# A change to a kernel

A Trainium2 kernel in Tile for eight cores. Each change is traced through the code before it is run; then its result is given, and at the end why.

## The inputs

From the reference program:

~~~python
D_MODEL = 2048
BATCH = 1
SEQ = 256
DEPTH = 1
CHUNK = 64
N_META = 16
LEAD_PAD = CHUNK - N_META
Q_BLOCK = 128
MIX_WIDTH = D_MODEL
RET_WIDTH = MIX_WIDTH // 2
MLA_WIDTH = MIX_WIDTH - RET_WIDTH
RET_HEADS = 8
RET_HEAD_DIM = RET_WIDTH // RET_HEADS
MLA_HEADS = 8
MLA_V_DIM = MLA_WIDTH // MLA_HEADS
MLA_NOPE_DIM = 128
MLA_ROPE_DIM = 64
Q_LORA = 512
KV_LORA = 256
MLA_QK_DIM = MLA_NOPE_DIM + MLA_ROPE_DIM
D_FF = 4 * D_MODEL
ROPE_BASE = 10000.0
EPS = 1e-6
IN_SIZES = [RET_WIDTH, RET_WIDTH, RET_WIDTH, RET_WIDTH, Q_LORA, KV_LORA, MLA_ROPE_DIM]
IN_WIDTH = int(sum(IN_SIZES))
IN_SPLITS = [int(v) for v in np.cumsum(IN_SIZES)[:-1]]
kernel_name = "hymba_retention_mla_streaming_block"
_drawn_inputs = setup_float32
def setup_float32(seed: int = 0) -> dict:
    key = jax.random.key(0)
    ks = jax.random.split(key, 16)
    f32 = jnp.float32
    def w(k, shape, fan_in):
        return jax.random.normal(k, shape, f32) * (fan_in ** -0.5)
    def gain(k, shape):
        return 1.0 + 0.02 * jax.random.normal(k, shape, f32)
    return {
        "x": jax.random.normal(ks[0], (BATCH, SEQ, D_MODEL), f32),
        "meta_tokens": jax.random.normal(ks[1], (N_META, D_MODEL), f32),
        "norm_mix_g": gain(ks[2], (DEPTH, D_MODEL)),
        "w_in": w(ks[3], (DEPTH, D_MODEL, IN_WIDTH), D_MODEL),
        "ret_out_g": gain(ks[4], (DEPTH, RET_WIDTH)),
        "q_norm_g": gain(ks[5], (DEPTH, Q_LORA)),
        "w_uq": w(ks[6], (DEPTH, Q_LORA, MLA_HEADS * MLA_QK_DIM), Q_LORA),
        "kv_norm_g": gain(ks[7], (DEPTH, KV_LORA)),
        "w_uk": w(ks[8], (DEPTH, KV_LORA, MLA_HEADS * MLA_NOPE_DIM), KV_LORA),
        "w_uv": w(ks[9], (DEPTH, KV_LORA, MLA_HEADS * MLA_V_DIM), KV_LORA),
        "mla_out_g": gain(ks[10], (DEPTH, MLA_WIDTH)),
        "w_o": w(ks[11], (DEPTH, MIX_WIDTH, D_MODEL), MIX_WIDTH),
        "norm_mlp_g": gain(ks[12], (DEPTH, D_MODEL)),
        "w_up": w(ks[13], (DEPTH, D_MODEL, D_FF), D_MODEL),
        "w_down": w(ks[14], (DEPTH, D_FF, D_MODEL), D_FF),
        "final_norm_g": gain(ks[15], (D_MODEL,)),
    }
def setup_float32(seed=0):
    import zlib
    import numpy as np
    out = dict(_drawn_inputs(seed))
    spreads = {}
    factors = {'ret_out_g': 8.0,
     'q_norm_g': 4.841,
     'kv_norm_g': 3.386,
     'mla_out_g': 4.997,
     'norm_mlp_g': 3.66,
     'final_norm_g': 2.751}
    for name, (base, spread) in spreads.items():
        noise = np.random.default_rng([zlib.crc32(name.encode()), seed]).standard_normal(out[name].shape)
        drawn = base * np.exp(spread * noise) if base else spread * noise
        out[name] = __import__('jax').numpy.asarray(drawn.astype(out[name].dtype))
    for name, factor in factors.items():
        out[name] = (out[name] * factor).astype(out[name].dtype)
    return out
def setup_inputs():
    return {k: jnp.asarray(v).astype(jnp.bfloat16) for k, v in setup_float32(0).items()}
~~~

## The kernel

This version passes the check below. Parts that the changes do not touch are left out, as marked.

~~~python
import numpy as np
import ml_dtypes
import concourse.bass as bass
from concourse import mybir
from concourse.replica_groups import get_hbm_peer
BF = mybir.dt.bfloat16
F32 = mybir.dt.float32
ACT = mybir.ActivationFunctionType
ALU = mybir.AluOpType
AX = mybir.AxisListType
EPS = 1e-6
SCALE = 192 ** -0.5
NEG = -3.0e38
ALL8 = ("core_a", "core_b", "hbm")
GROUPS = [list(range(8))]
def input_shard_spec():
    return {
        "x": (None, ALL8, None),
        "meta_tokens": (ALL8, None),
        "q_norm_g": (None, ALL8),
        "kv_norm_g": (None, ALL8),
        "ret_out_g": (None, ALL8),
# ... lines 23 to 31 left out
class _Table:
    def __init__(self):
        self.cols, self.parts, self.at = {}, [], 0
    def add(self, name, arr):
        a = np.zeros((128, arr.shape[1]), np.float32)
        a[: arr.shape[0]] = arr
        self.cols[name] = (self.at, arr.shape[1])
        self.at += arr.shape[1]
        self.parts.append(a)
    def array(self):
        return np.concatenate(self.parts, 1).astype(ml_dtypes.bfloat16)
# ... lines 43 to 61 left out
    end = _Table()
    pos = np.arange(272, dtype=np.float64)
    def rope(dim):
        inv = 1.0 / (10000.0 ** (np.arange(0, dim, 2, dtype=np.float64) / dim))
        ang = pos[None, :] * inv[:, None]
        c, s = np.cos(ang), np.sin(ang)
        return np.concatenate([c, c], 0), np.concatenate([s, -s], 0)
# ... lines 69 to 80 left out
    for T in range(2):
# ... lines 82 to 99 left out
def kernel(tc, ins, outs):
    nc = tc.nc
    out = outs[0]
    early, late, end, mask_np, dec_np, dem_np = _tables()
# ... lines 104 to 109 left out
    V, S, P = nc.vector, nc.scalar, nc.tensor
    SYNC = mybir.DependencyInfo(mybir.DependencyClass.Sync, mybir.DependencyReason.DATA)
    def gate(dma, inst):
        tc.add_manual_dep(dma.ins, inst.ins.name, SYNC, reason="load behind the exchange")
    with tc.sbuf_pool(name="sb", bufs=1) as sb, tc.psum_pool(name="ps", bufs=7) as pp, tc.psum_pool(name="pw", bufs=1) as pw, tc.manual_schedule():
        cnt = [0]
        def ps(dt=F32):
            cnt[0] += 1
            n = 512 if dt == F32 else 1024
            return pp.tile([128, n], dt, name=f"ps{cnt[0]}", tag="b")
        def st(shape, dt, name, **kw):
            return sb.tile(shape, dt, name=name, **kw)
# ... lines 122 to 125 left out
        te = st([128, early.at], BF, "te")
        nc.sync.dma_start(out=xr[:], in_=ins["x"][0].rearrange("t (q f) -> (t q) f", q=4))
        S.dma_start(out=te[:], in_=early_d[:, :])
        nc.gpsimd.dma_start(out=xmr[:], in_=ins["meta_tokens"].rearrange("t (q f) -> (t q) f", q=4))
        nc.gpsimd.dma_start(out=grow[:], in_=ins["norm_mix_g"][0, :].rearrange("(k p) -> k p", p=128))
        tl = st([128, late.at], BF, "tl")
        S.dma_start(out=tl[:], in_=late_d[:, :])
        S.preload_act_table_set("natural_log_exp_and_others")
        nc.gpsimd.memset(grow2[:], 1.0)
        pid = nc.sync.partition_id()
        w_in = ins["w_in"]
        def ld_in(t, c0, n, k0=0, k1=16):
            return nc.sync.dma_start(out=t, in_=w_in[0, k0 * 128 : k1 * 128, bass.ds(c0, n)].rearrange("(k p) c -> p k c", p=128))
        wlat = st([128, 16, 104], BF, "wlat")
        ld_in(wlat[:, :, 0:64], pid * 64 + 4096, 64)
        ld_in(wlat[:, :, 64:96], pid * 32 + 4608, 32)
        ld_in(wlat[:, :, 96:104], pid * 8 + 4864, 8)
        nc.sync.dma_start(out=grow2[0:1, 0:64], in_=ins["q_norm_g"][:, :])
        nc.sync.dma_start(out=grow2[0:1, 64:96], in_=ins["kv_norm_g"][:, :])
        nc.sync.dma_start(out=grow2[1:2, :], in_=ins["ret_out_g"][:, :])
        nc.sync.dma_start(out=grow2[2:3, :], in_=ins["mla_out_g"][:, :])
        nc.sync.dma_start(out=grow2[3:5, :], in_=ins["norm_mlp_g"][0, :].rearrange("(k p) -> k p", p=128))
        uk = st([128, 2, 128], BF, "uk")
        nc.sync.dma_start(out=uk[:], in_=ins["w_uk"][0].rearrange("(q t) c -> q t c", t=2))
        tn = st([128, end.at], BF, "tn")
        kro = st([66, 272], BF, "kro")
        qro = st([66, 256], BF, "qro")
        nc.sync.dma_start(out=kro[64:66, :], in_=mask_d[:, 0:272])
        nc.sync.dma_start(out=qro[64:66, :], in_=mask_d[:, 272:528])
        def tab(name, rows=128, a=0, n=None):
            src, t = next((d, t) for d, t in ((early, te), (late, tl), (end, tn)) if name in d.cols)
            c0, w = src.cols[name]
            n = w if n is None else n
            return t[0:rows, c0 + a : c0 + a + n]
# ... lines 160 to 172 left out
        wps = pw.tile([128, 512], F32, name="wps")
        def warm(n, cols=256):
            for _ in range(n):
                P.matmul(wps[:, 0:cols], lhsT=wsrc[:, 0:128], rhs=wsrc[:, 0:cols], start=True, stop=True)
        uA = [st([128, 8, n, 34], BF, f"uA{h}") for h, n in enumerate((8, 4, 4))]
        xres = st([128, 8, 2, 32], BF, "xres")
        cqT = st([128, 4, 272], BF, "cqT")
        ckT = st([128, 2, 272], BF, "ckT")
        krT = st([64, 272], BF, "krT")
        ssl = st([16, 272], BF, "ssl")
        qb = st([128, 272], BF, "qb")
        kb = st([128, 272], BF, "kb")
        retA = [st([128, 8, 128], BF, f"retA{T}") for T in range(2)]
        mlaA = st([128, 8, 256], BF, "mlaA")
        ssA = st([8, 256], BF, "ssA")
        hA = [[st([128, 8, 128], BF, f"hA{T}{t}") for t in range(2)] for T in range(2)]
        hres = [st([128, 256], BF, f"hres{T}") for T in range(2)]
        recv = [[[st([128, 256], BF, f"recv{T}_{q}_{h}") for h in range(2)] for q in range(4)] for T in range(2)]
        fin = [[st([128, 2, 256], BF, f"fin{T}_{b}") for b in range(4)] for T in range(2)]
        shared = [*uA, xres, cqT, ckT, krT, ssl, qb, kb, *retA, mlaA, ssA, *hA[0], *hA[1], *hres, *(h for T in recv for q in T for h in q), *fin[0], *fin[1]]
        with tc.collective(replica_groups=GROUPS, shared_outs=[t[:] for t in shared], sems=48) as cc:
            sems = list(cc.sems)
            def send(*pairs):
                sem = sems.pop()
                inc = 0
                for dst, src, k in pairs:
                    inc += cc.remote_dma_broadcast_einops(dst, src, remote_sem=sem, **k)
                cc.wait_inc(sem, inc, acquire=[d for d, _, _ in pairs])
                return cc.last_trigger
            ALL = dict(repeat="R p f -> S p R f")
            A2A = dict(rearrange="R (S p) f -> S (R p) f")
            ssx = st([128, 1], F32, "ssx")
            ssxm = st([8, 1], F32, "ssxm")
            junk = st([128, 512], BF, "junk")
            V.scalar_tensor_tensor(junk[:], xr[:], 1.0, xr[:], op0=ALU.mult, op1=ALU.mult, accum_out=ssx[:])
            junkm = st([8, 512], BF, "junkm")
            S.activation(junkm[:], xmr[:], ACT.Square, accum_out=ssxm[:])
            warm(8)
            tpx = [ps(BF), ps(BF)]
            def turn_x(h):
                for c in range(2):
                    sl = slice(h * 256 + c * 128, h * 256 + c * 128 + 128)
                    P.transpose(tpx[h][:, c * 136 : c * 136 + 128], xr[:, sl], ident)
                    P.transpose(tpx[h][:, c * 136 + 128 : c * 136 + 136], xmr[:, sl], ident[0:8, 0:8])
# ... lines 217 to 220 left out
            rp = ps()
            P.matmul(rp[:, 0:34], lhsT=onesf[:], rhs=dgx[:, 0:34], start=True, stop=False)
            P.matmul(rp[:, 0:34], lhsT=onesf[0:8, :], rhs=dgx[0:8, 34:68], start=False, stop=True)
            gp = ps(BF)
            P.transpose(gp[:, 0:16], grow[:], ident[0:16, 0:16])
# ... lines 226 to 233 left out
            def gain_x(h):
                src = tpx[h][:, 0:272].rearrange("p (c j q) -> p c q j", c=2, q=4)
                V.tensor_mul(ug[h][:], src, gcq[:, 2 * h : 2 * h + 2].unsqueeze(3).to_broadcast([128, 2, 4, 34]))
            gain_x(0)
            xraw = st([128, 16, 32], BF, "xraw")
            for h in range(2):
                src = tpx[h][:, 0:272].rearrange("p (c j q) -> p c q j", c=2, q=4)
                S.copy(xraw[:].rearrange("p (q c) j -> p c q j", c=4)[:, 2 * h : 2 * h + 2], src[:, :, :, 0:32])
            up_ = [st([128, n, 34], BF, f"up{h}") for h, n in enumerate((8, 4, 4))]
            for h, (src, n) in enumerate(((ug[0][:], 8), (ug[1][:, 0:1], 4), (ug[1][:, 1:2], 4))):
                gu = V.tensor_mul(up_[h][:], src.rearrange("p c q j -> p (c q) j"), rep[:].unsqueeze(1).to_broadcast([128, n, 34]))
                send((uA[h][:].rearrange("p r k j -> p r (k j)"), up_[h][:].rearrange("p k j -> p (k j)"), ALL))
                if h == 0:
                    gain_x(1)
            def u_of(k, a, b, n):
                q, c = k // 4, k % 4
                h, kk = (0, c * 4 + q) if c < 2 else (c - 1, q)
                return uA[h][:, a:b, kk, 0:n]
            wX = st([128, 16, 256], BF, "wX")
            x0 = pid * 128 + (pid % 2) * 896
            uq = st([128, 4, 192], BF, "uq")
            uv = st([128, 2, 128], BF, "uv")
            gate(ld_in(wX[:, 0:4, :], x0, 256, 0, 4), gu)
            nc.sync.dma_start(out=uq[:], in_=ins["w_uq"][0].rearrange("(q t) c -> q t c", t=4))
            ld_in(wX[:, 4:8, :], x0, 256, 4, 8)
            nc.sync.dma_start(out=uv[:], in_=ins["w_uv"][0].rearrange("(q t) c -> q t c", t=2))
            wv = st([128, 16, 128], BF, "wv")
            wg = st([128, 16, 128], BF, "wg")
            cent = st([128, 128], BF, "cent")
            V.tensor_scalar(cent[:], ident, -1.0 / 128, None, ALU.add)
            def proj(p, w, m, k0, k1, n=34, by_piece=False):
                for i in range(k0, k1):
                    k = (i % 4) * 4 + i // 4 if by_piece else i
                    P.matmul(p[0:m, 0 : 8 * n], lhsT=w[:, k, :], rhs=u_of(k, 0, 8, n), start=(i == 0), stop=(i == 15))
            def halves(p, m):
                v = p[0:m, 0:272].rearrange("p (r j) -> p r j", r=8)
                return v[:, :, 0:32], v[:, :, 32:34]
            def tok3(t, m):
                return t[0:m, 16:272].rearrange("p (r j) -> p r j", r=8), t[0:m, 0:16].rearrange("p (r j) -> p r j", r=8)
            gp2 = ps(BF)
            gc2 = st([128, 5], F32, "gc2")
            warm(11)
            P.transpose(gp2[:, 0:5], grow2[:], ident[0:5, 0:5])
            V.tensor_copy(gc2[:], gp2[:, 0:5])
            warm(4)
            pl = ps()
            proj(pl, wlat, 104, 0, 16, by_piece=True)
# ... lines 281 to 289 left out
            )
            warm(5)
            sql = st([104, 8, 34], BF, "sql")
            S.activation(sql[:].rearrange("p r j -> p (r j)"), pl[0:104, 0:272], ACT.Square)
            pX = [ps(), ps()]
            def proj_x(k0, k1):
                for k in range(k0, k1):
                    for h in range(2):
                        P.matmul(pX[h][:, 0:272], lhsT=wX[:, k, h * 128 : h * 128 + 128], rhs=u_of(k, 0, 8, 34), start=(k == 0), stop=(k == 15))
            proj_x(0, 3)
            psl = ps()
            P.matmul(psl[0:2, 16:272], lhsT=tab("latind", 104), rhs=sql[:, :, 0:32], start=True, stop=True)
            gpsl = P.matmul(psl[0:2, 0:16], lhsT=tab("latind", 104), rhs=sql[:, :, 32:34], start=True, stop=True)
            sslp = st([2, 272], BF, "sslp")
            gss = V.tensor_copy(sslp[:], psl[0:2, 0:272])
            send((ssl[:], sslp[:], dict(repeat="R p f -> S (R p) f")))
            gate(ld_in(wX[:, 8:12, :], x0, 256, 8, 12), gpsl)
            ld_in(wX[:, 12:16, :], x0, 256, 12, 16)
            ld_in(wv[:, 0:8, :], pid * 128 + 2048, 128, 0, 8)
            ld_in(wv[:, 8:16, :], pid * 128 + 2048, 128, 8, 16)
            dec = st([128, 384], BF, "dec")
            dem = st([16, 256], BF, "dem")
            nc.sync.dma_start(out=dem[:], in_=dem_d[bass.ds(pid, 1), :, :].rearrange("o p c -> (o p) c"))
            nc.sync.dma_start(out=dec[:], in_=dec_d[bass.ds(pid, 1), :, :].rearrange("o p c -> (o p) c"))
            ld_in(wg[:, 0:8, :], pid * 128 + 3072, 128, 0, 8)
            wo = st([128, 16, 256], BF, "wo")
            wo_d = ins["w_o"][0].rearrange("(k p) c -> p k c", p=128)
            proj_x(3, 8)
            def rope(o, x, n, a, cname, sname, rows):
                name = f"{o.tensor.name}_{cname}"
                t1 = st([rows, n], BF, name + "_t1")
                t2 = st([rows, n], BF, name + "_t2")
                h = rows // 2
                V.tensor_mul(t1[:], x, tab(cname, rows, a, n))
                sin = tab(sname, rows, a, n)
                V.tensor_mul(t2[0:h, :], x[h:rows, :], sin[h:rows, :])
                V.tensor_mul(t2[h:rows, :], x[0:h, :], sin[0:h, :])
                V.tensor_add(o, t1[:], t2[:])
            pkn = ps()
            for t in range(2):
                P.matmul(pkn[:, 0:272], lhsT=uk[:, t, :], rhs=ckT[:, t, :], start=(t == 0), stop=(t == 1))
            pvv = ps()
            for i, (a, m) in enumerate(((16, 128), (144, 128), (0, 16))):
                for t in range(2):
                    P.matmul(pvv[0:m, i * 128 : i * 128 + 128], lhsT=ckT[:, t, a : a + m], rhs=uv[:, t, :], start=(t == 0), stop=(t == 1))
# ... lines 335 to 362 left out
            def score(T):
                nk = 144 if T == 0 else 272
                tok = slice(T * 128, T * 128 + 128)
                sc = ps()
                P.matmul(sc[:, 0:nk], lhsT=qn[:, tok], rhs=kn[:, 0:nk], start=True, stop=False)
                P.matmul(sc[:, 0:nk], lhsT=qro[:, tok], rhs=kro[:, 0:nk], start=False, stop=True)
                return sc
            NK = (144, 272)
            sc = [score(0), score(1)]
            xs = [st([128, 272], BF, f"xs{h}") for h in range(2)]
            for h in range(2):
                (ox, om_), (ix, im_) = tok3(xs[h], 128), halves(pX[h], 128)
                S.copy(ox, ix)
                gxs = S.copy(om_, im_)
            mx = [st([128, 1], F32, f"mx{T}") for T in range(2)]
            nb = [st([128, 1], F32, f"nb{T}") for T in range(2)]
# ... lines 379 to 381 left out
            for T in range(2):
                V.reduce_max(mx[T][:], sc[T][:, 0 : NK[T]], axis=AX.X)
                V.tensor_scalar(nb[T][:], mx[T][:], rq[:, T : T + 1], -1.0, ALU.mult, ALU.mult)
                S.activation(pe[T][:], sc[T][:, 0 : NK[T]], ACT.Exp, bias=nb[T][:], scale=rq[:, T : T + 1], accum_out=sm[T][:])
            wup = [st([128, 16, 256], BF, f"wup{c}") for c in range(4)]
            def ld_up(c, t, r0=0, r1=8):
                src = ins["w_up"][0, :, c * 256 : c * 256 + 256].rearrange("(r t p) c -> p r t c", t=2, p=128)
                return nc.sync.dma_start(out=wup[c][:].rearrange("p (r t) c -> p r t c", t=2)[:, r0:r1, t, :], in_=src[:, r0:r1, t, :])
            gate(ld_in(wg[:, 8:16, :], pid * 128 + 3072, 128, 8, 16), gxs)
            nc.sync.dma_start(out=wo[:, 8:16, :], in_=wo_d[:, 8:16, :])
            ld_up(0, 0, 0, 4)
            sem = sems.pop()
            for arm in tc.SwitchCoreId([mybir.EngineType.Pool], n=128):
                peer = get_hbm_peer(arm.pa)
                for h in range(2):
                    to = (arm.pa.pnc, arm.pa.rid) if h == arm % 2 else (peer.peer_pid, peer.peer_routing_id)
                    cc.remote_dma((qb, kb)[arm % 2][:], xs[h][:], remote_sem=sem, pid=to[0], routing_id=to[1], dma_engine_mask=peer.peer_dma_mask)
            cc.wait_inc(sem, 32, acquire=[qb[:], kb[:]])
            send((xres[:].rearrange("p r t j -> p r (t j)"), xraw[:].rearrange("p k j -> p (k j)"), dict(rearrange="R p (S f) -> S p R f")))
            for T in range(2):
                V.reciprocal(sm[T][:], sm[T][:])
                V.scalar_tensor_tensor(pn[T][:], pe[T][:], sm[T][:], rkv[:, 0 : NK[T]], op0=ALU.mult, op1=ALU.mult)
            ptx0 = st([128, 256], BF, "ptx0")
            ptx1 = st([128, 128], BF, "ptx1")
            ptm = st([16, 256], BF, "ptm")
            def turn(T, eng):
                tok = slice(T * 128, T * 128 + 128)
                tp = ps(BF)
                P.transpose(tp[:, 128:256], pn[T][:, 16:144], ident)
                P.transpose(tp[0:16, 0:128], pn[T][:, 0:16], ident)
                if T:
                    P.transpose(tp[:, 256:384], pn[T][:, 144:272], ident)
                eng(ptx0[:, tok], tp[:, 128:256])
                eng(ptm[:, tok], tp[0:16, 0:128])
                if T:
                    eng(ptx1[:], tp[:, 256:384])
            qr = st([128, 256], BF, "qr")
            pv = ps()
            proj(pv, wv, 128, 0, 12)
            turn(0, S.copy)
            proj(pv, wv, 128, 12, 16)
            vs = st([128, 272], BF, "vs")
            vx, vm_ = halves(pv, 128)
            ox, om_ = tok3(vs, 128)
            S.copy(ox, vx)
            S.copy(om_, vm_)
            turn(1, S.copy)
            pg = [ps(), ps()]
            def gate_proj(T, k0, k1):
                for k in range(k0, k1):
                    P.matmul(pg[T][:, 0:128], lhsT=wg[:, k, :], rhs=u_of(k, 4 * T, 4 * T + 4, 32), start=(k == 0), stop=(k == 15))
            gate_proj(0, 0, 8)
            om = ps()
            P.matmul(om[:, 0:256], lhsT=vm[:, 0, :], rhs=ptx0[:], start=True, stop=False)
            P.matmul(om[:, 0:256], lhsT=vm[0:16, 2, :], rhs=ptm[:], start=False, stop=False)
            P.matmul(om[:, 128:256], lhsT=vm[:, 1, :], rhs=ptx1[:], start=False, stop=True)
            kr = st([128, 272], BF, "kr")
            rope(qr[:], qb[:, 16:272], 256, 16, "cosr", "sinr", 128)
            rope(kr[:], kb[:], 272, 0, "cosr", "sinr", 128)
            mlap = st([128, 256], BF, "mlap")
            gm = S.activation(mlap[:], om[:, 0:256], ACT.Copy, scale=gc2[:, 2:3])
            send((mlaA[:], mlap[:], ALL))
            sqm = st([128, 256], BF, "sqm")
            S.activation(sqm[:], om[:, 0:256], ACT.Square)
            s0 = ps()
            P.matmul(s0[:, 0:256], lhsT=kr[:, 16:144], rhs=qr[:], start=True, stop=True)
            P.matmul(s0[:, 256:384], lhsT=kr[:, 144:272], rhs=qr[:, 128:256], start=True, stop=True)
            s1 = ps()
            P.matmul(s1[0:16, 0:256], lhsT=kr[:, 0:16], rhs=qr[:], start=True, stop=True)
            sx = st([128, 384], BF, "sx")
            V.tensor_mul(sx[:], s0[:, 0:384], dec[:, 0:384])
            sxm = st([16, 256], BF, "sxm")
            V.tensor_mul(sxm[:], s1[0:16, 0:256], dem[:])
            pvc = [ps(), ps()]
            for i, (a, m) in enumerate(((16, 128), (0, 16), (144, 128))):
                P.matmul(pvc[i // 2][0:m, i % 2 * 128 : i % 2 * 128 + 128], lhsT=vs[:, a : a + m], rhs=cent[:], start=True, stop=True)
            vc = st([128, 3, 128], BF, "vc")
            S.copy(vc[:, 0, :], pvc[0][:, 0:128])
            S.copy(vc[0:16, 1, :], pvc[0][0:16, 128:256])
            S.copy(vc[:, 2, :], pvc[1][:, 0:128])
            gate_proj(0, 8, 12)
            psm = ps()
            P.matmul(psm[0:1, 0:256], lhsT=onesb[:, 0:1], rhs=sqm[:], start=True, stop=True)
            ssm = st([1, 256], BF, "ssm")
            gsm = S.copy(ssm[:], psm[0:1, 0:256])
            send((ssA[:], ssm[:], dict(repeat="R p f -> S (R p) f")))
            gate(ld_up(0, 0, 4, 8), gm)
            gate(nc.sync.dma_start(out=wo[:, 0:8, :], in_=wo_d[:, 0:8, :]), gsm)
            po = [ps(), ps()]
            tok = [slice(0, 128), slice(128, 256)]
            sqo, pvar, ro, gcl, sig, ww, gh = {}, {}, {}, {}, {}, {}, {}
            def ret_out(T):
                P.matmul(po[T][:, 0:128], lhsT=vc[:, 0, :], rhs=sx[:, tok[T]], start=True, stop=False)
                P.matmul(po[T][:, 0:128], lhsT=vc[0:16, 1, :], rhs=sxm[:, tok[T]], start=False, stop=(T == 0))
                if T:
                    P.matmul(po[T][:, 0:128], lhsT=vc[:, 2, :], rhs=sx[:, 256:384], start=False, stop=True)
            def ret_sq(T):
                sqo[T] = st([128, 128], BF, f"sqo{T}")
                S.activation(sqo[T][:], po[T][:, 0:128], ACT.Square)
            def ret_var(T):
                pvar[T] = ps()
                P.matmul(pvar[T][:, 0:128], lhsT=avgb[:], rhs=sqo[T][:], start=True, stop=True)
                if T == 0:
                    ret_ln(0)
            def ret_ln(T):
                ro[T] = st([128, 128], F32, f"ro{T}")
                S.activation(ro[T][:], pvar[T][:, 0:128], ACT.Ln, bias=epst[:])
            def silu_clamp(T):
                gcl[T] = st([128, 128], F32, f"gcl{T}")
                V.tensor_scalar(gcl[T][:], pg[T][:, 0:128], -40.0, None, ALU.max)
            def silu_exp(T):
                sig[T] = st([128, 128], F32, f"sig{T}")
                S.activation(sig[T][:], gcl[T][:], ACT.Exp, scale=-1.0)
            def silu_log(T):
                S.activation(sig[T][:], sig[T][:], ACT.Ln, bias=onesf[:, 0:1])
            def ret_w(T):
                ww[T] = st([128, 128], F32, f"w{T}")
                V.scalar_tensor_tensor(ww[T][:], gcl[T][:], gc2[:, 1:2], po[T][:, 0:128], op0=ALU.mult, op1=ALU.mult)
            def ret_rs(T):
                ll = st([128, 128], F32, f"ll{T}")
                V.scalar_tensor_tensor(ll[:], ro[T][:], 0.5, sig[T][:], op0=ALU.mult, op1=ALU.add)
                S.activation(ro[T][:], ll[:], ACT.Exp, scale=-1.0)
            def ret_send(T):
                retp = st([128, 128], BF, f"retp{T}")
                g = V.tensor_mul(retp[:], ww[T][:], ro[T][:])
                send((retA[T][:], retp[:], ALL))
                return g
# ... lines 509 to 512 left out
            def mla_proj(T, t):
                p = pm[T, t] = ps()
                for r in range(8):
                    P.matmul(p[:, 0:128], lhsT=wo[:, 8 + r, t * 128 : t * 128 + 128], rhs=mlaA[:, r, tok[T]], start=(r == 0), stop=(r == 7))
            def mla_rows(T, t):
                m_ = mt[T][t]
                V.tensor_mul(m_[:], pm[T, t][:, 0:128], repm[:, tok[T]])
                mv = m_[:].rearrange("p (r j) -> p r j", r=4)
                V.tensor_add(mv, mv, xres[:, 4 * T : 4 * T + 4, t, :])
                S.activation(mg[T][t][:], m_[:], ACT.Copy, scale=gc2[:, 3 + t : 4 + t])
            def ret_proj(T, t):
                p = pr[T, t] = ps()
                for r in range(8):
                    P.matmul(p[:, 0:128], lhsT=wo[:, r, t * 128 : t * 128 + 128], rhs=retA[T][:, r, :], start=(r == 0), stop=(r == 7))
            def h_send(T, t):
                hg = st([128, 128], BF, f"hg{T}{t}")
                gh[T, t] = V.scalar_tensor_tensor(hg[:], pr[T, t][:, 0:128], gc2[:, 3 + t : 4 + t], mg[T][t][:], op0=ALU.mult, op1=ALU.add)
                send((hA[T][t][:], hg[:], ALL))
# ... lines 531 to 563 left out
            g_ret1 = ret_send(1)
            warm(3)
            mla_rows(1, 0)
            for t in range(2):
# ... lines 568 to 571 left out
                ret_proj(1, t)
                h_send(1, t)
            hb = st([128, 2, 256], BF, "hb")
            for T in range(2):
                for t in range(2):
                    V.tensor_add(hb[:, t, tok[T]], pr[T, t][:, 0:128], mt[T][t][:])
            ld_up(0, 1, 0, 4)
            gate(ld_up(0, 1, 4, 8), g_ret0)
            ld_up(1, 0, 0, 4)
            gate(ld_up(1, 0, 4, 8), gh[1, 0])
            ld_up(1, 1)
            nc.sync.dma_start(out=tn[:], in_=end_d[:, :])
            gfin = st([128, 256], BF, "gfin")
            nc.sync.dma_start(out=gfin[:], in_=ins["final_norm_g"][:].rearrange("(b f) -> b f", f=256).unsqueeze(1).to_broadcast([8, 16, 256]))
            for c in (2, 3):
                for h in range(2):
                    ld_up(c, h)
            act = st([128, 8, 256], BF, "act")
            def up(fs, T):
                pp_ = [ps() for _ in fs]
                for t in range(2):
                    for f, p in zip(fs, pp_):
                        for r in range(8):
                            P.matmul(p[:, 0:128], lhsT=wup[f // 2][:, r * 2 + t, (f % 2) * 128 : (f % 2) * 128 + 128], rhs=hA[T][t][:, r, :], start=(t == 0 and r == 0), stop=(t == 1 and r == 7))
                for f, p in zip(fs, pp_):
                    r_ = st([128, 128], F32, f"relu{f}{T}", tag="relu", bufs=2)
                    S.activation(r_[:], p[:, 0:128], ACT.Relu)
                    V.scalar_tensor_tensor(act[:, f, T * 128 : T * 128 + 128], p[:, 0:128], 0.0, r_[:], op0=ALU.max, op1=ALU.mult)
            r2 = []
            bsf = st([128, 128], F32, "bsf")
            shs, hq1 = [], []
            identf = st([128, 128], F32, "identf")
            def square_stats():
                V.tensor_copy(bsf[:], tab("bsum"))
                V.tensor_copy(identf[:], ident)
                for T in range(2):
                    sh = st([128, 1], F32, f"sh{T}")
                    S.activation(junk[:, 0:256], hres[T][:], ACT.Square, accum_out=sh[:])
                    shs.append(sh)
            def finish_stats():
                for T in range(2):
                    sh = shs[T]
                    p1 = ps()
                    P.matmul(p1[:, 0:1], lhsT=bsf[:], rhs=sh[:], start=True, stop=True)
                    r_ = st([128, 1], F32, f"r2{T}")
                    ms = st([128, 1], F32, f"ms{T}")
                    V.tensor_scalar(ms[:], p1[:, 0:1], 1.0 / 2048, EPS, ALU.mult, ALU.add)
                    V.reciprocal(r_[:], ms[:])
                    r2.append(r_)
                    if T:
                        hq = st([128, 256], F32, "hq1")
                        V.tensor_scalar_mul(hq[:], hres[T][:], ms[:])
                        hq1.append(hq)
            up((0, 1), 0)
            for T in range(2):
                tp2 = ps(BF)
                for t in range(2):
                    P.transpose(tp2[:, t * 128 : t * 128 + 128], hb[:, t, T * 128 : T * 128 + 128], ident)
                hs = st([128, 256], BF, f"hs{T}")
                ghs = V.tensor_copy(hs[:], tp2[:, 0:256])
                send((hres[T][:], hs[:], A2A))
            wdn = []
            wdn_d = ins["w_down"][0].rearrange("(f p) c -> p f c", p=128)
            for q in range(4):
                t = st([128, 8, 512], BF, f"wdn{q}", tag=f"a{q}")
                nc.sync.dma_start(out=t[:], in_=wdn_d[:, :, q * 512 : q * 512 + 512])
                wdn.append(t)
            up((0, 1), 1)
            for T in range(2):
                up((2, 3), T)
            for c in range(2, 4):
                for T in range(2):
                    up((2 * c,), T)
                    up((2 * c + 1,), T)
            def down_mm(p, T, q, cs, f0=0, f1=8):
                for f in range(f0, f1):
                    P.matmul(p, lhsT=act[:, f, T * 128 : T * 128 + 128], rhs=wdn[q][:, f, cs], start=(f == 0), stop=(f == 7))
            g_part = [None]
            def part_of(T, q, h, src):
                part = st([128, 256], BF, f"part{T}_{q}_{h}", tag=f"part{h}", bufs=3)
                g_part[0] = S.copy(part[:], src)
                return recv[T][q][h][:], part[:], A2A
            def down(T, q, between=None):
                p = ps()
                down_mm(p[:], T, q, slice(0, 512), 0, 5)
                if between:
                    between()
                down_mm(p[:], T, q, slice(0, 512), 5, 8)
                send(*(part_of(T, q, h, p[:, 256 * h : 256 * h + 256]) for h in range(2)))
            def down_last(T, q):
                for h in range(2):
                    p = ps()
                    down_mm(p[:, 0:256], T, q, slice(256 * h, 256 * h + 256))
                    send(part_of(T, q, h, p[:, 0:256]))
            def finish_sum(T, py, q0, q1, first):
                for q in range(q0, q1):
                    o = py[32 * q : 32 * q + 32, 0:256]
                    P.matmul(o, lhsT=tab("sela"), rhs=recv[T][q][0][:], start=first, stop=False)
                    P.matmul(o, lhsT=tab("selb"), rhs=recv[T][q][1][:], start=False, stop=True)
            def finish_rs(T, sy):
                p1 = ps()
                P.matmul(p1[:, 0:1], lhsT=bsf[:], rhs=sy[:], start=True, stop=True)
                rf = st([128, 1], F32, f"rf{T}")
                S.activation(rf[:], p1[:, 0:1], ACT.Ln, bias=epst[:], scale=1.0 / 2048)
                S.activation(rf[:], rf[:], ACT.Exp, scale=-0.5)
                return rf
            def finish_out(T, yo):
                for b in range(4):
                    send((fin[T][b][:], yo[32 * b : 32 * b + 32, :], dict(repeat="R (b j) f -> S (R j) b f", sizes=dict(b=2))))
            def finish_store(T, behind=None):
                for b in range(4):
                    d = nc.sync.dma_start(out=out[0, T * 128 : T * 128 + 128, b * 512 : b * 512 + 512], in_=fin[T][b][:].rearrange("p b f -> p (b f)"))
                    if behind is not None:
                        gate(d, behind)
            down(0, 0)
            square_stats()
# ... lines 688 to 692 left out
            down(1, 1)
            py0 = ps()
            finish_sum(0, py0, 0, 4, True)
            y0 = st([128, 256], F32, "y0")
            sy0 = st([128, 1], F32, "sy0")
            yo0 = st([128, 256], BF, "yo0")
            V.scalar_tensor_tensor(y0[:], py0[:, 0:256], r2[0][:], hres[0][:], op0=ALU.mult, op1=ALU.add)
            S.activation(junk[:, 0:256], y0[:], ACT.Square, accum_out=sy0[:])
            def finish0():
                rf = finish_rs(0, sy0)
                V.scalar_tensor_tensor(yo0[:], y0[:], rf[:], gfin[:], op0=ALU.mult, op1=ALU.mult)
                finish_out(0, yo0)
            down(1, 2, finish0)
            down_last(1, 3)
            finish_store(0, g_part[0])
            py1 = ps()
            P.matmul(py1[:, 0:256], lhsT=identf[:], rhs=hq1[0][:], start=True, stop=False)
            finish_sum(1, py1, 0, 4, False)
            sy1 = st([128, 1], F32, "sy1")
            S.activation(junk[:, 0:256], py1[:, 0:256], ACT.Square, scale=r2[1][:], accum_out=sy1[:])
            yg1 = st([128, 256], F32, "yg1")
            V.scalar_tensor_tensor(yg1[:], py1[:, 0:256], r2[1][:], gfin[:], op0=ALU.mult, op1=ALU.mult)
            rf1 = finish_rs(1, sy1)
            yo1 = st([128, 256], BF, "yo1")
            V.tensor_scalar_mul(yo1[:], yg1[:], rf1[:])
            finish_out(1, yo1)
            finish_store(1)
~~~

## The check

Each version is built for the chip and then run in the instruction-level simulator with its race detector on. The run must end, and the outputs must be finite and agree with the reference within bounds. A version can fail by a data race, a semaphore race, a deadlock, NaN or inf, wrong values, a read of memory that it has not written, or a refusal by the build. The simulator fills memory that was never written with NaN and refuses most reads of bytes that still belong to an earlier tile. Tile gives a tile its slot at its first write; tiles of one tag take their slots in the order in which the code first writes them, while other ready work may be reordered; a deadlock over slots is found when the kernel is built.

## Change 1, to the kernel above

~~~diff
--- before.py
+++ after.py
@@ -134,6 +134,7 @@
         nc.gpsimd.memset(grow2[:], 1.0)
         pid = nc.sync.partition_id()
         w_in = ins["w_in"]
+        par = P.partition_id() % 2
         def ld_in(t, c0, n, k0=0, k1=16):
             return nc.sync.dma_start(out=t, in_=w_in[0, k0 * 128 : k1 * 128, bass.ds(c0, n)].rearrange("(k p) c -> p k c", p=128))
         wlat = st([128, 16, 104], BF, "wlat")
@@ -180,6 +181,7 @@
         ckT = st([128, 2, 272], BF, "ckT")
         krT = st([64, 272], BF, "krT")
         ssl = st([16, 272], BF, "ssl")
+        vr = st([128, 272], BF, "vr")
         qb = st([128, 272], BF, "qb")
         kb = st([128, 272], BF, "kb")
         retA = [st([128, 8, 128], BF, f"retA{T}") for T in range(2)]
@@ -189,7 +191,7 @@
         hres = [st([128, 256], BF, f"hres{T}") for T in range(2)]
         recv = [[[st([128, 256], BF, f"recv{T}_{q}_{h}") for h in range(2)] for q in range(4)] for T in range(2)]
         fin = [[st([128, 2, 256], BF, f"fin{T}_{b}") for b in range(4)] for T in range(2)]
-        shared = [*uA, xres, cqT, ckT, krT, ssl, qb, kb, *retA, mlaA, ssA, *hA[0], *hA[1], *hres, *(h for T in recv for q in T for h in q), *fin[0], *fin[1]]
+        shared = [*uA, xres, cqT, ckT, krT, ssl, qb, kb, vr, *retA, mlaA, ssA, *hA[0], *hA[1], *hres, *(h for T in recv for q in T for h in q), *fin[0], *fin[1]]
         with tc.collective(replica_groups=GROUPS, shared_outs=[t[:] for t in shared], sems=48) as cc:
             sems = list(cc.sems)
             def send(*pairs):
@@ -207,7 +209,7 @@
             V.scalar_tensor_tensor(junk[:], xr[:], 1.0, xr[:], op0=ALU.mult, op1=ALU.mult, accum_out=ssx[:])
             junkm = st([8, 512], BF, "junkm")
             S.activation(junkm[:], xmr[:], ACT.Square, accum_out=ssxm[:])
-            warm(8)
+            warm(1)
             tpx = [ps(BF), ps(BF)]
             def turn_x(h):
                 for c in range(2):
@@ -257,7 +259,7 @@
             nc.sync.dma_start(out=uq[:], in_=ins["w_uq"][0].rearrange("(q t) c -> q t c", t=4))
             ld_in(wX[:, 4:8, :], x0, 256, 4, 8)
             nc.sync.dma_start(out=uv[:], in_=ins["w_uv"][0].rearrange("(q t) c -> q t c", t=2))
-            wv = st([128, 16, 128], BF, "wv")
+            wv = st([128, 8, 256], BF, "wv")
             wg = st([128, 16, 128], BF, "wg")
             cent = st([128, 128], BF, "cent")
             V.tensor_scalar(cent[:], ident, -1.0 / 128, None, ALU.add)
@@ -305,13 +307,15 @@
             send((ssl[:], sslp[:], dict(repeat="R p f -> S (R p) f")))
             gate(ld_in(wX[:, 8:12, :], x0, 256, 8, 12), gpsl)
             ld_in(wX[:, 12:16, :], x0, 256, 12, 16)
-            ld_in(wv[:, 0:8, :], pid * 128 + 2048, 128, 0, 8)
-            ld_in(wv[:, 8:16, :], pid * 128 + 2048, 128, 8, 16)
+            for h in range(2):
+                src = w_in[0, bass.ds((pid % 2) * 1024 + h * 512, 512), bass.ds(pid * 128 - (pid % 2) * 128 + 2048, 256)]
+                nc.sync.dma_start(out=wv[:, 4 * h : 4 * h + 4, :], in_=src.rearrange("(k p) c -> p k c", p=128))
+            ld_in(wg[:, 0:8, :], pid * 128 + 3072, 128, 0, 8)
+            ld_in(wg[:, 8:16, :], pid * 128 + 3072, 128, 8, 16)
             dec = st([128, 384], BF, "dec")
             dem = st([16, 256], BF, "dem")
             nc.sync.dma_start(out=dem[:], in_=dem_d[bass.ds(pid, 1), :, :].rearrange("o p c -> (o p) c"))
             nc.sync.dma_start(out=dec[:], in_=dec_d[bass.ds(pid, 1), :, :].rearrange("o p c -> (o p) c"))
-            ld_in(wg[:, 0:8, :], pid * 128 + 3072, 128, 0, 8)
             wo = st([128, 16, 256], BF, "wo")
             wo_d = ins["w_o"][0].rearrange("(k p) c -> p k c", p=128)
             proj_x(3, 8)
@@ -387,9 +391,8 @@
             def ld_up(c, t, r0=0, r1=8):
                 src = ins["w_up"][0, :, c * 256 : c * 256 + 256].rearrange("(r t p) c -> p r t c", t=2, p=128)
                 return nc.sync.dma_start(out=wup[c][:].rearrange("p (r t) c -> p r t c", t=2)[:, r0:r1, t, :], in_=src[:, r0:r1, t, :])
-            gate(ld_in(wg[:, 8:16, :], pid * 128 + 3072, 128, 8, 16), gxs)
-            nc.sync.dma_start(out=wo[:, 8:16, :], in_=wo_d[:, 8:16, :])
-            ld_up(0, 0, 0, 4)
+            gate(nc.sync.dma_start(out=wo[:, 8:16, :], in_=wo_d[:, 8:16, :]), gxs)
+            ld_up(0, 0)
             sem = sems.pop()
             for arm in tc.SwitchCoreId([mybir.EngineType.Pool], n=128):
                 peer = get_hbm_peer(arm.pa)
@@ -397,7 +400,6 @@
                     to = (arm.pa.pnc, arm.pa.rid) if h == arm % 2 else (peer.peer_pid, peer.peer_routing_id)
                     cc.remote_dma((qb, kb)[arm % 2][:], xs[h][:], remote_sem=sem, pid=to[0], routing_id=to[1], dma_engine_mask=peer.peer_dma_mask)
             cc.wait_inc(sem, 32, acquire=[qb[:], kb[:]])
-            send((xres[:].rearrange("p r t j -> p r (t j)"), xraw[:].rearrange("p k j -> p (k j)"), dict(rearrange="R p (S f) -> S p R f")))
             for T in range(2):
                 V.reciprocal(sm[T][:], sm[T][:])
                 V.scalar_tensor_tensor(pn[T][:], pe[T][:], sm[T][:], rkv[:, 0 : NK[T]], op0=ALU.mult, op1=ALU.mult)
@@ -416,15 +418,25 @@
                 if T:
                     eng(ptx1[:], tp[:, 256:384])
             qr = st([128, 256], BF, "qr")
-            pv = ps()
-            proj(pv, wv, 128, 0, 12)
+            pv = [ps(), ps()]
+            vp = st([128, 2, 272], BF, "vp")
+            def value_proj(k0, k1):
+                for k in range(k0, k1):
+                    c, q = k % 4, k // 4
+                    slot = par * 2 + (q + (c * 4 if c < 2 else 0))
+                    for h in range(2):
+                        P.matmul(pv[h][:, 0:272], lhsT=wv[:, k, h * 128 : h * 128 + 128], rhs=uA[max(c - 1, 0)][:, :, bass.ds(slot, 1), :], start=(k == 0), stop=(k == 7))
+            value_proj(0, 6)
             turn(0, S.copy)
-            proj(pv, wv, 128, 12, 16)
-            vs = st([128, 272], BF, "vs")
-            vx, vm_ = halves(pv, 128)
-            ox, om_ = tok3(vs, 128)
-            S.copy(ox, vx)
-            S.copy(om_, vm_)
+            value_proj(6, 8)
+            for h in range(2):
+                S.copy(vp[:, h, :], pv[h][:, 0:272])
+            sem = sems.pop()
+            for arm in tc.SwitchCoreId([mybir.EngineType.Pool], n=128):
+                peer = get_hbm_peer(arm.pa)
+                cc.remote_dma(vr[:], vp[:, 1 - arm % 2, :], remote_sem=sem, pid=peer.peer_pid, routing_id=peer.peer_routing_id, dma_engine_mask=peer.peer_dma_mask)
+            cc.wait_inc(sem, 16, acquire=[vr[:]])
+            send((xres[:].rearrange("p r t j -> p r (t j)"), xraw[:].rearrange("p k j -> p (k j)"), dict(rearrange="R p (S f) -> S p R f")))
             turn(1, S.copy)
             pg = [ps(), ps()]
             def gate_proj(T, k0, k1):
@@ -443,6 +455,12 @@
             send((mlaA[:], mlap[:], ALL))
             sqm = st([128, 256], BF, "sqm")
             S.activation(sqm[:], om[:, 0:256], ACT.Square)
+            pvc = [ps(), ps(), ps()]
+            def centre(t, first):
+                v = t.rearrange("p h (r j) -> p h r j", r=8)
+                for i, (a, b, c0, c1, m) in enumerate(((0, 4, 0, 32, 128), (0, 8, 32, 34, 16), (4, 8, 0, 32, 128))):
+                    P.matmul(pvc[i][0:m, 0:128], lhsT=v[:, :, a:b, c0:c1], rhs=cent[:], start=first, stop=not first)
+            centre(vp[:, bass.ds(par, 1), :], True)
             s0 = ps()
             P.matmul(s0[:, 0:256], lhsT=kr[:, 16:144], rhs=qr[:], start=True, stop=True)
             P.matmul(s0[:, 256:384], lhsT=kr[:, 144:272], rhs=qr[:, 128:256], start=True, stop=True)
@@ -452,20 +470,18 @@
             V.tensor_mul(sx[:], s0[:, 0:384], dec[:, 0:384])
             sxm = st([16, 256], BF, "sxm")
             V.tensor_mul(sxm[:], s1[0:16, 0:256], dem[:])
-            pvc = [ps(), ps()]
-            for i, (a, m) in enumerate(((16, 128), (0, 16), (144, 128))):
-                P.matmul(pvc[i // 2][0:m, i % 2 * 128 : i % 2 * 128 + 128], lhsT=vs[:, a : a + m], rhs=cent[:], start=True, stop=True)
             vc = st([128, 3, 128], BF, "vc")
+            centre(vr[:].unsqueeze(1), False)
             S.copy(vc[:, 0, :], pvc[0][:, 0:128])
-            S.copy(vc[0:16, 1, :], pvc[0][0:16, 128:256])
-            S.copy(vc[:, 2, :], pvc[1][:, 0:128])
+            S.copy(vc[0:16, 1, :], pvc[1][0:16, 0:128])
+            V.tensor_copy(vc[:, 2, :], pvc[2][:, 0:128])
             gate_proj(0, 8, 12)
             psm = ps()
             P.matmul(psm[0:1, 0:256], lhsT=onesb[:, 0:1], rhs=sqm[:], start=True, stop=True)
             ssm = st([1, 256], BF, "ssm")
             gsm = S.copy(ssm[:], psm[0:1, 0:256])
             send((ssA[:], ssm[:], dict(repeat="R p f -> S (R p) f")))
-            gate(ld_up(0, 0, 4, 8), gm)
+            gate(ld_up(0, 1, 0, 4), gm)
             gate(nc.sync.dma_start(out=wo[:, 0:8, :], in_=wo_d[:, 0:8, :]), gsm)
             po = [ps(), ps()]
             tok = [slice(0, 128), slice(128, 256)]
@@ -575,7 +591,6 @@
             for T in range(2):
                 for t in range(2):
                     V.tensor_add(hb[:, t, tok[T]], pr[T, t][:, 0:128], mt[T][t][:])
-            ld_up(0, 1, 0, 4)
             gate(ld_up(0, 1, 4, 8), g_ret0)
             ld_up(1, 0, 0, 4)
             gate(ld_up(1, 0, 4, 8), gh[1, 0])
@@ -599,29 +614,25 @@
                     V.scalar_tensor_tensor(act[:, f, T * 128 : T * 128 + 128], p[:, 0:128], 0.0, r_[:], op0=ALU.max, op1=ALU.mult)
             r2 = []
             bsf = st([128, 128], F32, "bsf")
-            shs, hq1 = [], []
+            hq1 = []
+            sh = st([128, 2], F32, "sh")
             identf = st([128, 128], F32, "identf")
             def square_stats():
                 V.tensor_copy(bsf[:], tab("bsum"))
                 V.tensor_copy(identf[:], ident)
                 for T in range(2):
-                    sh = st([128, 1], F32, f"sh{T}")
-                    S.activation(junk[:, 0:256], hres[T][:], ACT.Square, accum_out=sh[:])
-                    shs.append(sh)
+                    S.activation(junk[:, 0:256], hres[T][:], ACT.Square, accum_out=sh[:, T : T + 1])
             def finish_stats():
-                for T in range(2):
-                    sh = shs[T]
-                    p1 = ps()
-                    P.matmul(p1[:, 0:1], lhsT=bsf[:], rhs=sh[:], start=True, stop=True)
-                    r_ = st([128, 1], F32, f"r2{T}")
-                    ms = st([128, 1], F32, f"ms{T}")
-                    V.tensor_scalar(ms[:], p1[:, 0:1], 1.0 / 2048, EPS, ALU.mult, ALU.add)
-                    V.reciprocal(r_[:], ms[:])
-                    r2.append(r_)
-                    if T:
-                        hq = st([128, 256], F32, "hq1")
-                        V.tensor_scalar_mul(hq[:], hres[T][:], ms[:])
-                        hq1.append(hq)
+                p1 = ps()
+                P.matmul(p1[:, 0:2], lhsT=bsf[:], rhs=sh[:], start=True, stop=True)
+                r_ = st([128, 2], F32, "r2")
+                ms = st([128, 2], F32, "ms")
+                V.tensor_scalar(ms[:], p1[:, 0:2], 1.0 / 2048, EPS, ALU.mult, ALU.add)
+                V.reciprocal(r_[:], ms[:])
+                r2.extend([r_[:, 0:1], r_[:, 1:2]])
+                hq = st([128, 256], F32, "hq1")
+                V.tensor_scalar_mul(hq[:], hres[1][:], ms[:, 1:2])
+                hq1.append(hq)
             up((0, 1), 0)
             for T in range(2):
                 tp2 = ps(BF)
@@ -647,10 +658,11 @@
                 for f in range(f0, f1):
                     P.matmul(p, lhsT=act[:, f, T * 128 : T * 128 + 128], rhs=wdn[q][:, f, cs], start=(f == 0), stop=(f == 7))
             g_part = [None]
-            def part_of(T, q, h, src):
-                part = st([128, 256], BF, f"part{T}_{q}_{h}", tag=f"part{h}", bufs=3)
+            def part_of(T, q, h, src, c0=0):
+                n = src.shape[-1]
+                part = st([128, n], BF, f"part{T}_{q}_{h}_{c0}", tag=f"part{h}_{n}", bufs=3)
                 g_part[0] = S.copy(part[:], src)
-                return recv[T][q][h][:], part[:], A2A
+                return recv[T][q][h][:, c0 : c0 + n], part[:], A2A
             def down(T, q, between=None):
                 p = ps()
                 down_mm(p[:], T, q, slice(0, 512), 0, 5)
@@ -659,10 +671,10 @@
                 down_mm(p[:], T, q, slice(0, 512), 5, 8)
                 send(*(part_of(T, q, h, p[:, 256 * h : 256 * h + 256]) for h in range(2)))
             def down_last(T, q):
-                for h in range(2):
+                for h, c0, n in ((0, 0, 256), (1, 0, 128), (1, 128, 128)):
                     p = ps()
-                    down_mm(p[:, 0:256], T, q, slice(256 * h, 256 * h + 256))
-                    send(part_of(T, q, h, p[:, 0:256]))
+                    down_mm(p[:, 0:n], T, q, slice(256 * h + c0, 256 * h + c0 + n))
+                    send(part_of(T, q, h, p[:, 0:n], c0))
             def finish_sum(T, py, q0, q1, first):
                 for q in range(q0, q1):
                     o = py[32 * q : 32 * q + 32, 0:256]
@@ -670,7 +682,9 @@
                     P.matmul(o, lhsT=tab("selb"), rhs=recv[T][q][1][:], start=False, stop=True)
             def finish_rs(T, sy):
                 p1 = ps()
-                P.matmul(p1[:, 0:1], lhsT=bsf[:], rhs=sy[:], start=True, stop=True)
+                n = sy.shape[-1]
+                for i in range(n):
+                    P.matmul(p1[:, 0:1], lhsT=bsf[:], rhs=sy[:, i : i + 1], start=(i == 0), stop=(i == n - 1))
                 rf = st([128, 1], F32, f"rf{T}")
                 S.activation(rf[:], p1[:, 0:1], ACT.Ln, bias=epst[:], scale=1.0 / 2048)
                 S.activation(rf[:], rf[:], ACT.Exp, scale=-0.5)
@@ -696,7 +710,7 @@
             y0 = st([128, 256], F32, "y0")
             sy0 = st([128, 1], F32, "sy0")
             yo0 = st([128, 256], BF, "yo0")
-            V.scalar_tensor_tensor(y0[:], py0[:, 0:256], r2[0][:], hres[0][:], op0=ALU.mult, op1=ALU.add)
+            V.scalar_tensor_tensor(y0[:], py0[:, 0:256], r2[0], hres[0][:], op0=ALU.mult, op1=ALU.add)
             S.activation(junk[:, 0:256], y0[:], ACT.Square, accum_out=sy0[:])
             def finish0():
                 rf = finish_rs(0, sy0)
@@ -709,9 +723,9 @@
             P.matmul(py1[:, 0:256], lhsT=identf[:], rhs=hq1[0][:], start=True, stop=False)
             finish_sum(1, py1, 0, 4, False)
             sy1 = st([128, 1], F32, "sy1")
-            S.activation(junk[:, 0:256], py1[:, 0:256], ACT.Square, scale=r2[1][:], accum_out=sy1[:])
+            S.activation(junk[:, 0:256], py1[:, 0:256], ACT.Square, scale=r2[1], accum_out=sy1[:])
             yg1 = st([128, 256], F32, "yg1")
-            V.scalar_tensor_tensor(yg1[:], py1[:, 0:256], r2[1][:], gfin[:], op0=ALU.mult, op1=ALU.mult)
+            V.scalar_tensor_tensor(yg1[:], py1[:, 0:256], r2[1], gfin[:], op0=ALU.mult, op1=ALU.mult)
             rf1 = finish_rs(1, sy1)
             yo1 = st([128, 256], BF, "yo1")
             V.tensor_scalar_mul(yo1[:], yg1[:], rf1[:])
~~~

### Trace

1. The hunks in order.
- `par = P.partition_id() % 2`: a value on the PE queue.
- `vr` [128,272] BF joins the shared tiles.
- `warm(8)` becomes `warm(1)`, touching `wps` only.
- `wv` becomes [128,8,256], loaded from a runtime row half and a runtime column pair.
- Both `wg` halves load early. `wo[:, 8:16]`, `ld_up(0,0)` and `ld_up(0,1,0,4)` move.
- The `xres` send moves below a new peer exchange `vp` -> `vr`, which pops one more semaphore.
- `pv` becomes two banks and `pvc` three, with `centre` called twice.
- The statistics become [128,2] tiles.
- `part_of` takes `c0`, with tags `part{h}_{n}`, and `down_last` makes three sends.
- `finish_rs` loops over columns, and `r2` holds APs.

2. Which weights land in `wv`? The rows are `(pid % 2) * 1024 + h * 512`, 512 of them, into `wv[:, 4h:4h+4]`. Local tile k holds global K-tile 8·par+k. For pid 5, h=1, rows 1536..2047 go to tiles 4..7, the last legal row being 2047. Columns start at 5·128−128+2048=2560 and run 256 wide, covering heads 4 and 5. The highest column end is pid 6 or 7: 2816+256=3072, the end of the value block. Half h=0 is the even core's head and h=1 the odd core's.

3. Does the moving operand match those rows? `u_of` maps global k to q=k//4, c=k%4, with (0, c*4+q) for c<2 and (c−1, q) otherwise. The new `slot = par * 2 + (q + (c * 4 if c < 2 else 0))` uses local q, and global q is 2·par+q.
- k=0, par=1: global 8, `u_of` slot 2 of `uA[0]`; new slot 2, tile `uA[0]`.
- k=5, par=1: global 13, q=3, c=1, slot 7 of `uA[0]`; new 2+1+4=7.
- k=7, par=1: global 15, q=3, c=3, slot 3 of `uA[2]`; new 2+1=3, and `max(c - 1, 0)`=2.

The largest slot is 7 of 8 in `uA[0]` and 3 of 4 in the others. The operand is [128,8,1,34], 272 columns, against `pv[h][:, 0:272]`: under 512 fp32 and one bank. `par` comes from P, and the only users of `slot` and `bass.ds(par, 1)` are P.matmul.

4. Accumulation in `pv`: `start=(k == 0), stop=(k == 7)`, and `value_proj(0, 6)` then `(6, 8)` give eight steps for each h. `pv[0]` and `pv[1]` are different tiles and thus different banks, and `turn(0, ...)` transposes into a third. The Trainium skill (PSUM) states that a first matmul's clear covers only the bank of its own output, so neither group is disturbed.

5. The exchange. `S.copy(vp[:, h, :], pv[h][:, 0:272])` writes both halves before the Pool arms. Arm a sends `vp[:, 1 - arm % 2, :]` to the peer: even cores send h=1, the odd peer's head; odd cores send h=0. The core keeps `vp[:, par]`. Is the peer of opposite parity? The q/k exchange already depends on this: `x0` gives even cores the q columns and odd cores the k columns, and `(qb, kb)[arm % 2]` with `h == arm % 2` makes both reach each core. Each core receives one transfer here. The q/k exchange waits 32 for two transfers, so 16 is the full count for one. The semaphore is freshly popped, so nothing else meets that wait.

6. Who writes `vr` before `centre(vr[:].unsqueeze(1), False)`? Only the peer, under `acquire=[vr[:]]`, and no local code writes it. Could the two cores wait on each other? A peer's send needs its own `vp`, whose sources are `wv`, `uA` and PE work written earlier than any read of `vr`. On the Pool path the q/k exchange comes first on both cores and needs only `xs`. No edge leads back from `vr` into either send. The `xres` send now follows, and its reader `mla_rows` is later still.

7. `centre`: v is `[p, h=1, r=8, j=34]`.
- i=0: r 0..3, j 0..31, 128 columns, token r·32+j, tokens 0..127.
- i=1: r 0..7, j 32..33, 16 columns, meta r·2+j.
- i=2: r 4..7, 128 columns, tokens 128..255.

The removed code read `vs` at 16, 0 and 144 after `tok3`, which is the same order, and the copies put `pvc[0], pvc[1], pvc[2]` into vc 0, 1, 2. `pvc[1][0:16, 0:128]` replaces the old 128:256 half because it has its own bank. First call: start=True, stop=False. Second: start=False, stop=True. The intervening `s0` and `s1` clears are in other banks, so the second call adds to set bits. Linear centring of two bf16 partials gives the centred sum, with only an extra bf16 rounding.

8. Is the stationary operand legal? It is SBUF, K=128, with free dims 1×4×32 and steps inside the partition (34 and 1). The partition comes from dim 0 alone. An operand carries a 4-D pattern by the SBUF page of the Trainium skill, so this fits. The fast weight load is described there for a column step, and the skill does not say how it treats a two-level column pattern. That leaves some doubt about the build, not a finding.

9. PSUM slots, seven under tag "b". At `pvc`'s first write `pg[0]` is held, and `om`'s last reader, the `sqm` Square, is already written earlier. Then come pvc0, pvc1, pvc2, `s0` and `s1`: six with `pg[0]`, or seven if `om` is still draining. `psm` needs a slot after `V.tensor_mul(sx...)`, `sxm` and the three `vc` copies, which are all earlier in code and do not depend on `psm`. At `pv` the `sc` and `pX` readers have been written, so pv0, pv1 and `tp` find room. No cycle appears. The `vc` copies by S and V read different banks.

10. Loads. `wup[0]`: t=0 whole by `ld_up(0, 0)`; t=1 rows 0:4 behind `gm`, rows 4:8 behind `g_ret0`. Every piece is written before `up((0, 1), 0)`. `wg` 0:8 and 8:16 are written before `gate_proj`. `wo` is written 8:16 behind `gxs` and 0:8 behind `gsm`. Does `gsm` need something behind it on the SP queue? It needs `sqm`, the `vc` path and `gate_proj(0, 8, 12)`; `wv`, `wg`, `dec` and `dem` are all issued ahead. No loop.

11. Statistics. `sh[:, T:T+1]` is filled for both T in `square_stats`. One matmul gives `p1[:, 0:2]`, and `ms` and `r_` are [128,2]. `r2.extend` stores two [128,1] APs, and the three printed users drop `[:]` accordingly. `hq1` uses `hres[1]` and `ms[:, 1:2]`, as T=1 did. The call to `finish_stats` is in left-out lines, between calls that the hunks leave unchanged. `finish_rs` with n=1 issues one matmul with start and stop true, the former behaviour.

12. `down_last(1, 3)`: (0,0,256), (1,0,128) and (1,128,128) cover w_down columns 0:256, 256:384 and 384:512 of the q block. Destinations are `recv[1][3][0]` whole and both halves of `recv[1][3][1]`, each with its own semaphore and its own acquired slice. `finish_sum` reads the whole tile and so meets both waits. Tag `part1_128` has two uses with three slots. Semaphores: the printed pops grow by two, to about 36 with the left-out latent sends uncounted, against 48. SBUF grows by 544+1088−544+768, under 2 KiB.

13. Weighing: no fault was followed to a failure. The riskiest new access is the PE read of `vr` written by the peer, closed by `cc.wait_inc(sem, 16, acquire=[vr[:]])`; the runtime slot into `uA` is closed by the hand values of step 3. The remaining doubt is a builder refusal of the multi-dim stationary operand with a runtime offset. The forecast is that this version passes.

Verdict before the run: it passes the check (chance of passing: 80 in 100).

### Result

The version was refused by the build.

~~~text
AssertionError: matmul: the stationary operand (lhsT) lowers to [[544, 128], [34, 4], [1, 32]], which must be a [K, M] pattern with exactly one free dimension (got 3 dims including the partition dim); slice or rearrange lhsT so its free dims merge (the compiler back end: "RHS AP can only have one free dimension")
~~~

## Trying a fix

The message says that a matmul's stationary operand may have one free dimension, and that this `lhsT` lowers to two: `[34, 4]` and `[1, 32]`. The partition step 544 is 2·272, so it is `vp`, in the first `centre` call at `i=0`. The fault is `lhsT=v[:, :, a:b, c0:c1]`: it takes 32 of each rank's 34 columns, so the runs do not merge. The piece `i=2` has the same shape, `i=1` gives `[34, 8], [1, 2]`, and the call on `vr` repeats all three. The diff removed the reordering into `vs` that made these slices contiguous. A repair can supply token order before the matmuls. The copies out of `pv` into `vp` are the right place, because the exchange then carries that order into `vr` too.

~~~diff
--- before.py
+++ after.py
@@ -431,5 +431,7 @@
             value_proj(6, 8)
             for h in range(2):
-                S.copy(vp[:, h, :], pv[h][:, 0:272])
+                (ox, om_), (ix, im_) = tok3(vp[:, h, :], 128), halves(pv[h], 128)
+                S.copy(ox, ix)
+                S.copy(om_, im_)
             sem = sems.pop()
             for arm in tc.SwitchCoreId([mybir.EngineType.Pool], n=128):
@@ -458,7 +460,6 @@
             pvc = [ps(), ps(), ps()]
             def centre(t, first):
-                v = t.rearrange("p h (r j) -> p h r j", r=8)
-                for i, (a, b, c0, c1, m) in enumerate(((0, 4, 0, 32, 128), (0, 8, 32, 34, 16), (4, 8, 0, 32, 128))):
-                    P.matmul(pvc[i][0:m, 0:128], lhsT=v[:, :, a:b, c0:c1], rhs=cent[:], start=first, stop=not first)
+                for i, (a, m) in enumerate(((16, 128), (0, 16), (144, 128))):
+                    P.matmul(pvc[i][0:m, 0:128], lhsT=t[:, :, a : a + m], rhs=cent[:], start=first, stop=not first)
             centre(vp[:, bass.ds(par, 1), :], True)
             s0 = ps()
~~~

Each `lhsT` is now 128 or 16 adjacent columns behind a dimension of size one, which the message's own lowering already dropped, so one free dimension remains. The two copies per half cover columns 16:272 and 0:16, so every byte sent to `vr` is written. Tiles, slots and semaphore counts stay as they were. The remaining risks are the runtime offset `par` in a stationary operand and a fault elsewhere in this large change that the refusal hid. Chance of passing: 82 in 100.

The patched version passed the check.

The run confirms that token-ordered runs of one free dimension pass the build and the rest of the check, with `par` as a runtime offset; the patched version was not run on a chip. It cures the fault and adds no ordering. It gives up the single copy per half of `vp` for two, as the removed `vs` code used. The edits were tested only together.

## Why change 1 failed

The rule comes from the message: `lhsT` must be a [K, M] pattern whose free dimensions merge into one. Two neighbouring free dimensions with non-zero steps merge when the outer step equals the inner count times the inner step; one of size one drops out. Before the change, `tok3` put the values into token order in `vs`, so `lhsT=vs[:, a : a + m]` was a single run.

On a chip. The build refuses this version, so no program exists and nothing reaches a chip.

The trace in hindsight. Step 8 reached the exact operand and let it go: "An operand carries a 4-D pattern by the SBUF page of the Trainium skill, so this fits." It took the general operand layout as the bound, where the build limits the stationary operand more tightly. It wrote the steps 34 and 1 without asking whether they merge. The printed code gave a hint, though not the rule: multi-run patterns such as `u_of` appeared as rhs, while printed lhsT operands such as `kr`, `ckT` and `w[:, k, :]` were single runs.

Step 8 and step 13 did name the doubt about the build, and it deserved more weight. The runtime offset that step 13 coupled with it was harmless, since the patched version keeps it and passes. Step 7 checked that the columns were the right tokens, which holds, but not that lhsT may name them so.

Step 12's "about 36" semaphores is not an exact recount. With `ret_send` run twice and `h_send` four times, the printed sends come to 31, or 35 if four `down` calls sit in the left-out lines, as is likely. The limit of 48 gave no trouble in the patched version.

To carry over. When a change moves a reordering from a copy into a matmul's lhsT, write out the [step, count] pairs and check that the free dims merge into one. A multi-dim pattern that is accepted as rhs says nothing about lhsT.
